# A change to a kernel

A Trainium2 kernel in raw Bass. Each change is traced through the code before it is run; then its result is given, and at the end why.

## The inputs

From the reference program:

~~~python
D_MODEL = 1024
BATCH = 1
SEQ = 512
DEPTH = 2
CHUNK = 64
N_MIXERS = 4
Q_BLOCK = 128
EPS = 1e-6
SUBLN_EPS = 1e-5
NEG = -1e30
N_BUCKETS = 32
MAX_DISTANCE = 128
N_ATT_HEADS = 8
DA_HEADS = N_ATT_HEADS
DA_DIM = D_MODEL // (2 * DA_HEADS)
DA_VDIM = 2 * DA_DIM
CONV_WIDTH = 31
SA_HEADS = N_ATT_HEADS
SA_DIM = D_MODEL // SA_HEADS
SA_LATENT = 256
IDX_HEADS = 8
IDX_DIM = 64
TOPK_MAX = 256
SA_QBLOCK = 64
SA_IN = D_MODEL + SA_LATENT + IDX_HEADS * IDX_DIM + IDX_DIM + IDX_HEADS
SG_CHUNK = 128
SG_WIDTH = 2 * D_MODEL
SG_GROUPS = 8
FFN_DIM = 2816
FFN_CONV = 3
kernel_name = "hybrid_streaming_interleaved_trunk"
~~~

The reference program's inputs, by name, type and shape:

~~~text
x: float32 [1, 512, 1024]
c: float32 [1, 1024]
rel_table: float32 [32, 8]
ada_w: float32 [2, 1024, 6144]
ada_b: float32 [2, 6144]
norm_g: float32 [2, 2, 1024]
final_g: float32 [1024]
da_w_in: float32 [1, 1024, 3072]
da_lam: float32 [1, 4, 64]
da_subln_g: float32 [1, 128]
da_w_out: float32 [1, 1024, 1024]
cv_w_pw1: float32 [1, 1024, 2048]
cv_b_pw1: float32 [1, 2048]
cv_w_dw: float32 [1, 31, 1024]
cv_b_dw: float32 [1, 1024]
cv_ln_g: float32 [1, 1024]
cv_ln_b: float32 [1, 1024]
cv_w_pw2: float32 [1, 1024, 1024]
cv_b_pw2: float32 [1, 1024]
sa_w_in: float32 [0, 1024, 1864]
sa_kv_g: float32 [0, 256]
sa_w_uk: float32 [0, 256, 8, 128]
sa_w_uv: float32 [0, 256, 8, 128]
sa_w_out: float32 [0, 1024, 1024]
sg_w_in: float32 [0, 1024, 4096]
sg_b_in: float32 [0, 4096]
sg_ln_g: float32 [0, 2048]
sg_ln_b: float32 [0, 2048]
sg_w_s: float32 [0, 8, 128, 128]
sg_b_s: float32 [0, 8, 128]
sg_w_out: float32 [0, 2048, 1024]
sg_b_out: float32 [0, 1024]
ff_w_up: float32 [2, 1024, 5632]
ff_w_dw: float32 [2, 3, 5632]
ff_b_dw: float32 [2, 5632]
ff_w_down: float32 [2, 2816, 1024]
~~~

## The kernel

This version passes the check below. Parts that the changes do not touch are left out, as marked.

~~~python
from contextlib import ExitStack
from math import exp
import numpy as np
import concourse.bass as bass
from concourse import mybir
F32 = mybir.dt.float32
F32R = mybir.dt.float32r
ALU = mybir.AluOpType
ACT = mybir.ActivationFunctionType
P = 128
D = 1024
S = 512
DK = D // P
HEADS = 8
HD = D // (2 * HEADS)
QT = S // P
CHUNK = 64
FF = 2816
FM = FF // P
TAPS = 31
N_BUCKETS = 32
# ... lines 22 to 28 left out
RELS_PAD = 640
DOWN_K = (8, 7, 7)
TRI = (0, 1, 3, 6, 10)
PARAMS = {}
PARAM_COLS = 0
# ... lines 34 to 36 left out
    PARAMS[_name] = PARAM_COLS
    PARAM_COLS += _n
class Phase:
# ... lines 40 to 44 left out
    def after(self, per_group, groups):
        return Phase(self.group + self.groups, self.tile + self.per_group * self.groups, per_group, groups)
HEAD = Phase(0, 0, 3, HEADS)
# ... lines 48 to 88 left out
def trunk(nc, w_tiles, ada_w, params, x_in, consts, table, lam, scratch, out):
    with ExitStack() as ctx:
# ... lines 91 to 102 left out
        prm = sb("prm", [P, PARAM_COLS])
        mod = sb("mod", [P, 96])
        gain = sb("gain", [P, 4, DK])
        small = sb("small", [P, 64])
        cact = sb("cact", [P, DK])
        gated_bias = sb("gated_bias", [P, DK])
        ident = sb("ident", [P, P])
        ones = sb("ones", [P, P])
# ... lines 111 to 138 left out
        bias = sb("bias", [P, HEADS, S])
# ... lines 140 to 148 left out
        tables = at("tables", [P, RELS_PAD + 2 * P], F32, o_base)
        onehot, flip, mask = (tables[0:N_BUCKETS, 0:RELS_PAD], tables[:, RELS_PAD:RELS_PAD + P],
                              tables[:, RELS_PAD + P:RELS_PAD + 2 * P])
        o_at = o_base + 4 * (RELS_PAD + 2 * P)
        v_even = at("v_even", [P, S], F32, offset_of["v_hi"])
        v_odd = at("v_odd", [P, S], F32, offset_of["v_lo"])
        tab = at("tab", [N_BUCKETS, HEADS], F32, o_at)
        rel_rows = at("rel_rows", [HEADS, RELS_PAD], F32, o_at + 64)
        lam_t = at("lam_t", [P, 4, HD], F32, o_at + 64 + 4 * RELS_PAD)
        lam_p = at("lam_p", [P, 2, HD], F32, o_at + 64 + 4 * RELS_PAD + 16 * HD)
        first_sums = (acc[:], v_t[:], v_even[:], v_odd[:])
# ... lines 160 to 164 left out
        ada_first = [at(f"ada_first{p}", [P, 2, S], F32, o) for p, o in enumerate(homes_of_pieces)]
# ... lines 166 to 173 left out
        acc_p = sb("acc_p", [P, 2, S])
        prod = sb("prod", [P, PRODS, S])
        sig = sb("sig", [P, S])
        diag = sb("diag", [P, 2, pe_taps_of(DK - 1), P])
        delta = sb("delta", [P, S])
        rstd = sb("rstd", [P, S])
        dev_sq = sb("dev_sq", [P, DK, S])
# ... lines 181 to 187 stand in the diff
        ACC_B, ACC_A, TAPS_PE, SHIFT_AT = 4, 5, 6, 7
        SUM_AT, SQ_AT = 0, 1
        DELTA_AT, RSTD_AT, SILU_AT = 4, 5, 6
        params_in, consts_in = sem("params_in"), sem("consts_in")
        x_landed = [sem(f"x_landed{n}") for n in range(4)]
        raw_landed = [sem("raw_landed0"), sem("raw_landed1")]
        ada_first_landed = [sem(f"ada_first_landed{n}") for n in range(16)]
        lam_in, first_sum = sem("lam_in"), sem("first_sum")
# ... lines 196 to 214 left out
        o_copied, o_squared, ms_read, o_inv = sem("o_copied"), sem("o_squared"), sem("ms_read"), sem("o_inv")
# ... lines 216 to 221 left out
        ada_mm = sem("ada_mm")
        q_done, k_done, sc_done, pt_done = sem("q_done"), sem("k_done"), sem("sc_done"), sem("pt_done")
        o_done, ms_done, ysum_mm, dsq_mm = sem("o_done"), sem("ms_done"), sem("ysum_mm"), sem("dsq_mm")
        dve_step = sem("dve_step")
        dve_setup = sem("dve_setup")
        ada_used = sem("ada_used")
        sq_added = sem("sq_added")
        t_ready, h_ready = sem("t_ready"), sem("h_ready")
        sc_read = sem("sc_read")
        pt_read = sem("pt_read")
# ... lines 232 to 239 left out
        def col(name, n=0):
            if isinstance(n, int):
                return prm[:, PARAMS[name] + n:PARAMS[name] + n + 1]
            return prm[:, bass.ds(n + PARAMS[name], 1)]
        def mcol(n):
            return mod[:, n:n + 1] if isinstance(n, int) else mod[:, bass.ds(n, 1)]
# ... lines 246 to 253 left out
        EPS5, NEG_LAM, SUB_G, EPS6, LSUM, LEXP, TABLE = 0, 1, 2, 3, 4, 6, 50
        GATE_COL = 40
        NM, SM, RS = 8, 16, 24
        def sm(n, k=1):
            return small[:, n:n + k]
# ... lines 259 to 261 left out
                return 2 + 3 * l
            return 3 * (l // pg) + l % pg
        def z_of(i, mp):
            w = P * (i + 1)
            at_ = 2 * P * TRI[i] + mp * w
            return z[:, at_:at_ + w]
        PT0, SC0 = 2 + HEADS, 4
# ... lines 269 to 283 stand in the diff
            sp.dma_start(prm[:], params).then_inc(params_in, 16)
            def load_tile(ph, i, l):
                pg = ph.per_group
                if not (isinstance(i, int) and ph.tile + 2 * pg * i + l < 2):
                    sp.wait_ge(lo_done, lin(i, ph.tile + l - 1, 2 * pg))
                words = ph.chunks(l % pg) * P
                buf = (ph.tile + l) % 2
                sp.dma_start(w_raw[:, buf].rearrange("p k n -> p (k n)")[:, 0:words],
# ... lines 292 to 312 stand in the diff
                    sp.wait_ge(ada_used, lin(it, 2 * (16 + 4 * c + n - 1), 16))
                sp.dma_start(ada_buf[:, n % 2].rearrange("p k n -> p (k n)"), piece(ada_w, lin(it, 16 + 4 * c + n, 8)))\
                  .then_inc(ada_landed[n % 2], 16)
            with sp.Fori(0, 3) as it:
                for c in range(2):
                    for n in range(4):
                        if n < 3:
                            load_tile(HEAD_FROM_2, it, 3 * c + n)
                        load_ada(it, c, n)
            for c in range(2):
                for n in range(4):
                    if n < 2:
                        load_tile(OUT, 0, 2 * c + n)
                    load_ada(3, c, n)
            for l in range(4):
                load_tile(OUT, 1, l)
            def load_mid(i, n):
                sp.wait_ge(ada_used, lin(i, 2 * (4 * MID_CH + n - 1), 8))
                sp.dma_start(ada_mid[:, n % 2].rearrange("p k n -> p (k n)"), piece(ada_w, lin(i, 4 * MID_CH + n, 4)))\
                  .then_inc(ada_mid_landed[n % 2], 16)
            def load_late(i, n):
                sp.wait_ge(ada_used, lin(i, 2 * (4 * LATE_CH + n - 3), 8))
                sp.dma_start(ada_late[:, n].rearrange("p k n -> p (k n)"), piece(ada_w, lin(i, 4 * LATE_CH + n, 4)))\
                  .then_inc(ada_late_landed[n], 16)
            for l in range(4):
                load_tile(UP0, 0, l)
            sp.wait_ge(h_ready, 2 * DK)
            with sp.Fori(1, MID + 1) as i:
                for c in range(2):
                    for l in (2 * c, 2 * c + 1):
                        load_tile(UP0, i, l)
                    for n in (2 * c, 2 * c + 1):
                        load_mid(i - 1, n)
            with sp.Fori(MID + 1, UP0.bodies) as i:
# ... lines 347 to 350 left out
            sp.wait_ge(used, DOWN0.group)
# ... lines 352 to 362 left out
            for ph in (PW2, UP1, DOWN1):
                with sp.Fori(0, ph.bodies) as i:
                    for l in range(2 * ph.per_group):
                        load_tile(ph, i, l)
            for m in range(DK):
                sp.wait_ge(t_ready, 4 * DK + m + 1)
                sp.dma_start(out[:, m], x[:, m]).then_inc(store, 16)
            sp.wait_ge(store, 16 * DK)
        @block.gpsimd
        def _(pool):
            nc.gpsimd.memset(ones[:], 1.0).then_inc(ones_ready, 1)
            def lo_tile(ph, i, l):
                pg = ph.per_group
                pool.wait_ge(hi_done, lin(i, ph.tile + l + 1, 2 * pg))
                slot, k = slot_of(ph, i, l), ph.chunks(l % pg)
                nc.gpsimd.tensor_tensor(w_lo[:, slot, 0:k], w_raw[:, (ph.tile + l) % 2, 0:k],
                                        f(w_hi[:, slot, 0:k]), ALU.subtract).then_inc(lo_done, 1)
            def conv_part(i, c):
# ... lines 381 to 383 left out
                nc.gpsimd.tensor_tensor(acc_p[:, c], prod[:, b % PRODS], prod[:, (b + 1) % PRODS],
                                        ALU.add).then_inc(pool_conv, 2)
                for n in range(2, POOL_TAPS):
                    pool.wait_ge(prod_ready, lin(i, b + n + 1, 2 * POOL_TAPS))
                    pool.wait_ge(pool_conv, lin(i, b + n, 2 * POOL_TAPS))
                    nc.gpsimd.tensor_tensor(acc_p[:, c], acc_p[:, c], prod[:, (b + n) % PRODS],
                                            ALU.add).then_inc(pool_conv, 1)
            def bias_copy(g, par):
                nc.gpsimd.tensor_copy(tmps[par][:], tile_of(bias, g)).then_inc(bias_ready, 1)
            def mask_add(h):
                pool.wait_ge(pt_read, 3 + h)
                nc.gpsimd.tensor_tensor(bias[:, h, S - P:S], bias[:, h, S - P:S], mask, ALU.add)\
                  .then_inc(mask_done, 1)
            for l in range(5):
                lo_tile(HEAD, 0, l)
            for h in range(2):
# ... lines 400 to 407 stand in the diff
            with pool.Fori(0, 3) as it:
                for c in range(2):
                    for j in range(3):
                        lo_tile(HEAD_FROM_2, it, 3 * c + j)
                    pool.wait_ge(sc_read, lin(it, SC0 + 8 * (c + 1), 16))
                    bias_copy(lin(it, c + 2, 2), c)
            for i in range(OUT.bodies):
                for l in range(4):
                    lo_tile(OUT, i, l)
            for ph in (UP0, DOWN0):
                with pool.Fori(0, ph.bodies) as i:
                    for l in range(2 * ph.per_group):
                        lo_tile(ph, i, l)
            for l in range(4):
                lo_tile(PW1, 0, l)
            with pool.Fori(0, PW1.bodies - 1) as i:
                for c in range(2):
                    for l in (2 * c, 2 * c + 1):
                        lo_tile(PW1_FROM_2, i, l)
                    conv_part(i, c)
            for c in range(2):
                for l in (2 * c, 2 * c + 1):
                    lo_tile(PW2, 0, l)
# ... lines 431 to 435 left out
            for l in range(4):
                lo_tile(PW2, 1, l)
            for ph in (UP1, DOWN1):
                with pool.Fori(0, ph.bodies) as i:
                    for l in range(2 * ph.per_group):
                        lo_tile(ph, i, l)
# ... lines 442 to 449 stand in the diff
                pg = ph.per_group
                t = ph.tile + l
                act.wait_ge(raw_landed[t % 2], lin(i, 16 * (t // 2 + 1), 16 * pg))
                slot, k = slot_of(ph, i, l), ph.chunks(l % pg)
                nc.scalar.activation(w_hi[:, slot, 0:k], w_raw[:, t % 2, 0:k], ACT.Copy).then_inc(hi_done, 1)
            def slots_free(ph, i, c):
                act.wait_ge(used, lin(i, ph.group + c - 1, 2))
            def split_group(ph, i, c):
                slots_free(ph, i, c)
                for j in range(ph.per_group):
                    split_tile(ph, i, ph.per_group * c + j)
            def load_table(function):
                nc.scalar.activation(sm(TABLE), ones[:, 0:1], function)
            def inverse_rms(n):
                act.wait_ge(sq_added, DK * (n + 1))
# ... lines 465 to 472 stand in the diff
                    act.wait_ge(sq_added, m - 1)
                nc.scalar.activation(tmps[m % 2][:] if m else psum[:, FIRST_SQ], x[:, m], ACT.Square)\
                  .then_inc(sq_ready, 1)
            act.wait_ge(first_sum, 1)
            act.wait_ge(dve_step, 2)
# ... lines 478 to 493 stand in the diff
                act.wait_ge(pt_read, 2)
# ... lines 495 to 514 stand in the diff
                    return
                for m in range(DK):
                    hi_of_h(n, m)
                    if m == 2:
                        slots_free(then, 0, 1)
                    if m in (2, 4):
                        split_tile(then, 0, then.per_group + (m - 2) // 2)
            def qk_hi_of(it, c, par):
                act.wait_ge(q_done, lin(it, c + 1, 2))
# ... lines 524 to 534 stand in the diff
            def o_high(m):
                act.wait_ge(o_normed, m + 2)
                nc.scalar.activation(h_hi[:, m], o_t[:, m], ACT.Copy).then_inc(h_hi_ready, 1)
            def attend_act(it, c, splits, next_qk, highs=False):
                def exp_of(i, mp):
                    act.wait_ge(sc_read, lin(it, SC0 + 8 * c + 2 * i + mp + 1, 16))
                    if mp and i:
                        act.wait_ge(p_ready, lin(it, 4 * c + i, 8))
                    to = psum[:, OB, 0:P * (i + 1)] if mp else z_of(i, mp)
                    nc.scalar.activation(to, z_of(i, mp), ACT.Exp, bias=sm(NM + 2 * i + mp), scale=-1.0,
                                         accum_out=sm(SM + 2 * i + mp)).then_inc(exps, 1)
                def pt_hi_of(i):
                    act.wait_ge(pt_done, lin(it, PT0 + 5 * c + 2 + i, 10))
                    nc.scalar.activation(pt_hi[:, 0:i + 1, P * i:P * (i + 1)],
                                         psum[:, PT + (i + 1) % 2, 0:P * (i + 1)].rearrange("p (j q) -> p j q", q=P),
                                         ACT.Copy).then_inc(pt_hi_done, 1)
                def high(m):
                    if highs and m + EARLY < HEADS - 1:
# ... lines 553 to 557 left out
                act.wait_ge(pt_done, lin(it, PT0 + 5 * c + 1, 10))
                nc.scalar.activation(v_hi[:].rearrange("p j d -> p (j d)"), psum[:, PT],
                                     ACT.Copy).then_inc(v_hi_done, 1)
                high(1)
                if splits:
                    split_tile(*splits.pop(0))
# ... lines 564 to 588 left out
                nc.scalar.activation(tile_of(o_t, lin(it, c, 2)), psum[:, OB], ACT.Copy).then_inc(o_copied, 1)
# ... lines 590 to 597 left out
                nc.scalar.activation(o_sq[:], psum[:, OB], ACT.Ln, bias=sm(EPS5),
                                     scale=1.0 / (2 * HD)).then_inc(ms_read, 1)
                act.wait_ge(ms_read, lin(it, c + 2, 2))
                nc.scalar.activation(o_sq[:], o_sq[:], ACT.Exp, scale=-0.5).then_inc(o_inv, 1)
# ... lines 602 to 632 left out
            def up_phase(ph, then, layer):
                def group(i, c, nxt):
# ... lines 635 to 649 left out
                    nc.scalar.activation(tile_of(a_hi, m), psum[:, 2 * c], ACT.Copy).then_inc(a_hi_done, 1)
# ... lines 651 to 666 left out
            def conv_group(i, c, nxt, beside=()):
# ... lines 668 to 670 left out
                nc.scalar.activation(sig[:], psum[:, 2 * c + 1], ACT.Sigmoid,
                                     bias=col("b_pw1", lin(i, DK + c, 2))).then_inc(sig_ready, 1)
# ... lines 673 to 680 left out
                for n in range(POOL_TAPS):
# ... lines 682 to 685 left out
                    if n == 0:
                        nc.scalar.activation(prod[:, b % PRODS], u_pad[:, c, n:n + S], ACT.Identity,
                                             bias=col("b_dw", lin(i, c, 2)), scale=tap).then_inc(prod_ready, 1)
# ... lines 689 to 714 left out
            nc.scalar.activation(psum[:, DELTA_AT], delta[:], ACT.Copy).then_inc(delta_copied, 1)
            act.wait_ge(var_ready, 1)
            nc.scalar.activation(rstd[:], rstd[:], ACT.Ln, bias=sm(EPS6)).then_inc(log_ready, 1)
            act.wait_ge(log_ready, 4)
            nc.scalar.activation(psum[:, RSTD_AT], rstd[:], ACT.Exp, scale=-0.5).then_inc(ln_rstd, 1)
            load_table(ACT.Silu)
            for m in range(DK):
# ... lines 722 to 725 left out
                nc.scalar.activation(at_, y[:, m], ACT.Silu, bias=col("ln_b", m)).then_inc(ln_silu, 1)
                act.wait_ge(ln_silu, m + 1)
                nc.scalar.activation(h_hi[:, m], at_, ACT.Copy).then_inc(h_hi_ready, 1)
# ... lines 729 to 734 left out
        def _(pe):
            def mm3(dst, slot, k, rhs_hi, rhs_lo, first, last):
                nc.tensor.matmul(dst, w_hi[:, slot, k], rhs_hi, start=first, stop=False)
                nc.tensor.matmul(dst, w_hi[:, slot, k], rhs_lo, start=False, stop=False)
                return nc.tensor.matmul(dst, w_lo[:, slot, k], rhs_hi, start=False, stop=last)
            def weights_ready(ph, i, c, tiles):
                pe.wait_ge(lo_done, lin(i, ph.tile + ph.per_group * c + tiles, 2 * ph.per_group))
            def ada_product(bank, *totals):
                for j in range(4):
                    for n, total in enumerate(totals):
                        last = nc.tensor.matmul(psum[:, bank, j:j + 1], total[:, P * j:P * (j + 1)], ones[:, 0:1],
                                                start=(n == 0), stop=(n == len(totals) - 1))
                last.then_inc(ada_mm, 1)
            def square_sum(n, last):
                first = DK * (n + 1) - last
                pe.wait_ge(sq_added, first)
                nc.tensor.matmul(psum[:, OB], ones[:], rms[:], start=True, stop=False)
                for m in range(DK - last, DK):
                    pe.wait_ge(sq_ready, DK * n + m + 1)
                    nc.tensor.matmul(psum[:, OB], ones[:], tmps[m % 2][:], start=False,
                                     stop=(m == DK - 1)).then_inc(sq_added, 1)
# ... lines 756 to 788 stand in the diff
                             start=True, stop=True).then_inc(pt_done, 1)
            def first_qk(k):
                pe.wait_ge(h_ready, k + 1)
                q_last = mm3(psum[:, 0], 0, k, h_hi[:, k], h_lo[:, k], k == 0, k == DK - 1)
                if k == DK - 1:
                    q_last.then_inc(q_done, 1)
                k_last = mm3(psum[:, 1], 1, k, h_hi[:, k], h_lo[:, k], k == 0, k == DK - 1)
# ... lines 796 to 801 left out
            weights_ready(HEAD, 0, 0, 2)
            first_qk(0)
            first_qk(1)
            weights_ready(HEAD, 0, 0, 3)
            pe.wait_ge(pt_read, 2)
            first_v(0)
            first_v(1)
# ... lines 809 to 814 stand in the diff
                turn_bias(h)
            for k in range(4, DK):
                first_qk(k)
                if k < DK - 1:
                    turn_bias(k - 2)
            for k in range(4, DK):
# ... lines 821 to 826 stand in the diff
                i2 = it if base + c < 2 else it + 1
                weights_ready(ph, i2, cc, 2)
                pe.wait_ge(qk_lo, lin(it, 2 * (c + base), 4))
                for k in range(DK):
                    q_last = mm3(psum[:, 0], 3 * cc, k, h_hi[:, k], h_lo[:, k], k == 0, k == DK - 1)
                    if k == DK - 1:
# ... lines 833 to 846 left out
            def attention_steps(it, c):
                def scores(i):
# ... lines 849 to 851 left out
                    for mp in range(2):
                        pe.wait_ge(sc_read, lin(it, SC0 + 8 * c + 2 * i + mp - 1, 16))
# ... lines 854 to 860 left out
                def entry_free(e):
                    pe.wait_ge(pt_read, lin(it, PT0 + 6 * c + e - 1, 12))
                def turn_v():
                    pe.wait_ge(v_copied, lin(it, c + 1, 2))
                    entry_free(0)
                    for j in range(QT):
                        last = nc.tensor.transpose(psum[:, PT, P * j:P * (j + 1)], v_t[:, P * j:P * (j + 1)], ident[:])
                    last.then_inc(pt_done, 1)
                def turn_p(i):
                    pe.wait_ge(p_ready, lin(it, 4 * c + i + 1, 8))
                    entry_free(1 + i)
                    for j in range(i + 1):
                        last = nc.tensor.transpose(psum[:, PT + (i + 1) % 2, P * j:P * (j + 1)],
                                                   z_of(i, 0)[:, P * j:P * (j + 1)], ident[:])
                    last.then_inc(pt_done, 1)
                def output():
                    pe.wait_ge(pt_read, lin(it, PT0 + 6 * c + 5, 12))
                    pe.wait_ge(ms_read, lin(it, c + 1, 2))
                    for j in range(QT):
# ... lines 880 to 882 left out
                        last = nc.tensor.matmul(dst, v_lo[:, j], pt_hi[:, j, P * j:S], start=False, stop=(j == QT - 1))
                    last.then_inc(o_done, 1)
                def ada():
                    pe.wait_ge(ada_used, lin(it, 8 * (CH0 + c + 1), 16))
                    entry_free(5)
                    ada_product(PT + 1, acc[:])
                def mean_square():
                    pe.wait_ge(o_squared, lin(it, c + 1, 2))
                    nc.tensor.matmul(psum[:, OB], ones[:], o_sq[:], start=True, stop=True).then_inc(ms_done, 1)
# ... lines 892 to 898 left out
            def out_chunk(c, k):
# ... lines 900 to 902 left out
                for j in range(2):
                    last = mm3(psum[:, 2 * c + j], 3 * c + j, k, h_hi[:, k], h_lo[:, k], k == 0, k == DK - 1)
                if k == DK - 1:
                    last.then_inc(used, 1)
            pe.wait_ge(qk_lo, 2 * HEADS)
            chunks = {0: ((0, 0),), 1: ((0, 1),), 2: ((0, 2),), 3: ((0, 3),), 5: ((0, 4),), 7: ((0, 5), (0, 6)),
                      10: ((1, 0), (1, 1)), 12: ((1, 2),), 14: (), 15: tuple((1, k) for k in range(3, 7))}
            for gap, steps in sorted(attention_steps(3, 1).items()):
                for step in steps if gap != 14 else ():
                    step()
                for c, k in chunks[gap]:
                    if (c, k) == (1, 0):
                        pe.wait_ge(sc_read, SC0 + 8 * HEADS)
# ... lines 916 to 919 left out
            def pair(ph, i, c, ready=None, beside=()):
                weights_ready(ph, i, c, 2)
                for k in range(DK):
                    if ready is not None:
                        pe.wait_ge(h_ready, ready + k + 1)
                    for j in range(2):
                        last = mm3(psum[:, 2 * c + j], slot_of(ph, i, 2 * c + j), k, h_hi[:, k], h_lo[:, k],
# ... lines 927 to 930 left out
                last.then_inc(used, 1)
# ... lines 932 to 944 left out
            def down(ph, layer):
                def group(i, c):
                    weights_ready(ph, i, c, 3)
                    n = 0
                    for j in range(3):
                        for k in range(DOWN_K[j]):
                            if isinstance(i, int) and i == 0 and c == 0:
                                pe.wait_ge(act_ready, FM * layer + n + 1)
                            last = mm3(psum[:, 2 * c], 3 * c + j, k, a_hi[:, n], a_lo[:, n], n == 0, n == FM - 1)
                            n += 1
                    last.then_inc(used, 1)
# ... lines 956 to 962 left out
            def late_ada(total, first, n):
                pe.wait_ge(ada_used, lin(n, 8 * (first + 1), 8))
                pe.wait_ge(sc_read, lin(n, LATE0 + first - MID_CH, 1))
# ... lines 966 to 988 left out
            def pe_taps(t):
# ... lines 990 to 993 left out
                for n in range(pe_taps_of(t)):
                    tap = POOL_TAPS + n
                    last = nc.tensor.matmul(psum[:, TAPS_PE], diag[:, t % 2, n], u_pad[:, t % 2, tap:tap + S],
                                            start=(n == 0), stop=(n == pe_taps_of(t) - 1))
                last.then_inc(taps_mm, 1)
            def shift_sum(m):
                pe.wait_ge(y_ready, m + 3)
                last = nc.tensor.matmul(psum[:, SHIFT_AT], ones[:], y[:, m], start=(m == 0),
                                        stop=(m == SHIFT_TILES - 1))
                if m == SHIFT_TILES - 1:
                    last.then_inc(ysum_mm, 1)
            def dev_sums(n):
# ... lines 1006 to 1010 left out
                if m >= SHIFT_TILES:
                    last = nc.tensor.matmul(psum[:, SUM_AT], ones[:], y[:, m], start=(n == 0), stop=(n == DK - 1))
                if n == DK - 1:
                    last.then_inc(ysum_mm, 1)
# ... lines 1015 to 1043 left out
        def _(dve):
            own = Count()
            V = nc.vector
            V.memset(sm(EPS5), SUBLN_EPS).then_inc(dve_step, own.tick())
            V.memset(sm(EPS6), EPS).then_inc(dve_step, own.tick())
            def lambda_sums():
                dve.wait_ge(lam_in, 16)
                dve.wait_ge(params_in, 16)
                V.tensor_tensor(lam_p[:], lam_t[:, 0:4:2], lam_t[:, 1:4:2], ALU.mult).then_inc(dve_step, own.tick())
                dve.wait_ge(dve_step, own.now())
                V.reduce_sum(sm(LSUM, 2), lam_p[:], mybir.AxisListType.X).then_inc(dve_setup, 1)
                V.tensor_scalar(sm(SUB_G), col("subln_g"), 1.0 - LAMBDA_INIT, None, ALU.mult).then_inc(o_normed, 1)
            def add_squares(n, buf):
                dve.wait_ge(sq_ready, n)
                V.tensor_tensor(rms[:], rms[:], tmps[buf][:], ALU.add).then_inc(sq_added, 1)
            dve.wait_ge(dve_step, own.now())
            def ada_part(buf, k, total, first_at):
                scalar = cact[:, k:k + 1]
                if k == 0:
                    V.tensor_scalar(total, buf, scalar, None, ALU.mult).then_inc(ada_used, 1)
                else:
                    dve.wait_ge(ada_used, first_at)
                    V.scalar_tensor_tensor(out=total, in0=buf, scalar=scalar, in1=total,
                                           op0=ALU.mult, op1=ALU.add).then_inc(ada_used, 1)
            def first_squares():
                for m in range(1, DK):
                    dve.wait_ge(sq_ready, m + 1)
                    if m >= 2:
                        dve.wait_ge(sq_added, m)
                    V.tensor_tensor(rms[:] if m == DK - 1 else psum[:, FIRST_SQ], psum[:, FIRST_SQ], tmps[m % 2][:],
                                    ALU.add).then_inc(sq_added, 2 if m == 1 else 1)
            def first_chunk(ch):
                mine = [k for k in range(DK) if k not in PE_PARTS[ch]]
# ... lines 1077 to 1096 stand in the diff
                g = PARAMS["norm_g"] + lo
                V.scalar_tensor_tensor(out=gain[:, 0, lo:lo + 4], in0=mod[:, DK + lo:DK + lo + 4], scalar=1.0,
                                       in1=prm[:, g:g + 4], op0=ALU.add, op1=ALU.mult).then_inc(dve_step, own.tick())
                dve.wait_ge(dve_step, own.now())
            def gain_of(n, lo, hi):
                s, g = SHIFT[n] + DK, PARAMS["norm_g"] + DK * n
                V.tensor_scalar(gain[:, n, lo:hi], mod[:, s + lo:s + hi], 1.0, None, ALU.add)\
                 .then_inc(dve_step, own.tick())
                dve.wait_ge(dve_step, own.now())
                V.tensor_tensor(gain[:, n, lo:hi], gain[:, n, lo:hi], prm[:, g + lo:g + hi], ALU.mult)\
                 .then_inc(dve_step, own.tick())
                dve.wait_ge(dve_step, own.now())
            def norm_tiles(n, lo, hi):
                for m in range(lo, hi + 1):
                    if m < hi:
                        if m >= (3 if n else 2):
                            dve.wait_ge(h_ready, HI_AT[n] + m - (2 if n else 1))
                        V.scalar_tensor_tensor(out=turn(n, m), in0=x[:, m], scalar=gain[:, n, m:m + 1],
                                               in1=psum[:, OB],
                                               op0=ALU.mult, op1=ALU.mult).then_inc(t_ready, 1)
                    if m > lo:
                        dve.wait_ge(h_hi_ready, HI_AT[n] + m)
                        V.scalar_tensor_tensor(out=h_lo[:, m - 1], in0=turn(n, m - 1),
                                               scalar=mod[:, SHIFT[n] + m - 1:SHIFT[n] + m],
                                               in1=f(h_hi[:, m - 1]), op0=ALU.add, op1=ALU.subtract)\
                         .then_inc(h_ready, 1)
            first_squares()
# ... lines 1124 to 1130 stand in the diff
            norm_tiles(0, 0, DK // 2)
# ... lines 1132 to 1137 stand in the diff
            dve.wait_ge(ms_read, 1)
            V.tensor_tensor(sm(NEG_LAM), sm(LEXP + 1), sm(LEXP), ALU.subtract).then_inc(dve_step, own.tick())
            dve.wait_ge(dve_step, own.now())
            V.tensor_scalar(sm(NEG_LAM), sm(NEG_LAM), -LAMBDA_INIT, None, ALU.add).then_inc(dve_step, own.tick())
            def norm(n):
                if n < 4:
                    gain_of(n, 0, DK)
# ... lines 1145 to 1148 left out
                for m in range(DK):
                    V.scalar_tensor_tensor(out=x[:, m], in0=x[:, m], scalar=col("final_g", m),
                                           in1=psum[:, OB], op0=ALU.mult, op1=ALU.mult).then_inc(t_ready, 1)
            def qk_lo_of(it, c, par):
                dve.wait_ge(qk_hi, lin(it, 2 * c + 1, 4))
                V.scalar_tensor_tensor(out=q_lo[:, par], in0=psum[:, 0], scalar=HD ** -0.5, in1=f(q_hi[:, par]),
                                       op0=ALU.mult, op1=ALU.subtract).then_inc(qk_lo, 1)
# ... lines 1156 to 1158 left out
            def logits(it, c, i):
# ... lines 1160 to 1162 left out
                V.memset(sm(GATE_COL + QT * (c % 2) + i), 0.0).then_inc(dve_step, own.tick())
                for mp in range(2):
                    w = P * (i + 1)
                    V.tensor_tensor_reduce(z_of(i, mp), psum[:, SC + mp, 0:w],
                                           tmps[c % 2][:, S - w:S], -1.0, HUGE, ALU.add, ALU.min,
                                           sm(NM + 2 * i + mp)).then_inc(sc_read, 1)
# ... lines 1169 to 1171 left out
            def attend(it, c, next_qk, lows=False):
                def mix(i):
                    dve.wait_ge(exps, lin(it, 8 * c + 2 * i + 2, 16))
                    V.reciprocal(sm(RS + 2 * i, 2), sm(SM + 2 * i, 2)).then_inc(dve_step, own.tick())
# ... lines 1176 to 1180 left out
                    V.scalar_tensor_tensor(out=z_of(i, 0), in0=z_of(i, 0), scalar=sm(RS + 2 * i), in1=e1,
                                           op0=ALU.mult, op1=ALU.add).then_inc(p_ready, 1)
                def pt_lo_of(i):
                    dve.wait_ge(pt_hi_done, lin(it, 4 * c + i + 1, 8))
                    cols = slice(P * i, P * (i + 1))
                    V.tensor_tensor(pt_lo[:, 0:i + 1, cols],
                                    psum[:, PT + (i + 1) % 2, 0:P * (i + 1)].rearrange("p (j q) -> p j q", q=P),
                                    f(pt_hi[:, 0:i + 1, cols]), ALU.subtract).then_inc(pt_read, 1)
# ... lines 1189 to 1200 left out
                V.tensor_tensor(v_lo[:].rearrange("p j d -> p (j d)"), psum[:, PT],
                                f(v_hi[:].rearrange("p j d -> p (j d)")), ALU.subtract).then_inc(pt_read, 1)
# ... lines 1203 to 1222 left out
                def rest_of_ada():
                    ada(3)
                    dve.wait_ge(ada_mm, lin(it, CH0 + c + 1, 2))
# ... lines 1226 to 1229 left out
                    V.tensor_tensor(to, psum[:, PT + 1, 0:4], ab, ALU.add).then_inc(pt_read, 1)
# ... lines 1231 to 1239 left out
                V.scalar_tensor_tensor(out=o_g, in0=o_g, scalar=sm(SUB_G), in1=o_sq[:],
                                       op0=ALU.mult, op1=ALU.mult).then_inc(o_normed, 1)
# ... lines 1242 to 1262 left out
            def residual(i, c, ph, base, per_group, gate, last=False):
                dve.wait_ge(used, lin(i, ph.group + c + 1, 2))
                for j in range(per_group):
                    n = per_group * c + j
                    xt = tile_of(x, lin(i, n, 2 * per_group))
                    V.scalar_tensor_tensor(out=xt, in0=psum[:, 2 * c + j], scalar=mcol(lin(i, gate + n, 2 * per_group)),
                                           in1=xt, op0=ALU.mult, op1=ALU.add).then_inc(x_done, 1)
# ... lines 1270 to 1278 left out
            def late_out(first, n):
                dve.wait_ge(ada_mm, lin(n, first + 1, 1))
# ... lines 1281 to 1284 left out
                V.tensor_tensor(to, psum[:, 4, 0:4], ab, ALU.add).then_inc(sc_read, 1)
            def up(layer):
                def group(i, c):
# ... lines 1288 to 1290 left out
                    V.scalar_tensor_tensor(out=g[:, 1:S], in0=psum[:, 2 * c, 0:S - 1], scalar=w[1], in1=g[:, 1:S],
                                           op0=ALU.mult, op1=ALU.add).then_inc(dve_step, own.tick())
                    dve.wait_ge(pad_ready, lin(i, 2 * (FM * layer + c) + 2, 4))
                    V.scalar_tensor_tensor(out=v[:, 1:S], in0=psum[:, 2 * c + 1, 0:S - 1], scalar=w[5],
                                           in1=v[:, 1:S], op0=ALU.mult, op1=ALU.add).then_inc(dve_step, own.tick())
                    dve.wait_ge(dve_step, own.now(back=1))
                    V.scalar_tensor_tensor(out=g[:, 2:S], in0=psum[:, 2 * c, 0:S - 2], scalar=w[0], in1=g[:, 2:S],
                                           op0=ALU.mult, op1=ALU.add).then_inc(conv_g, 1)
                    dve.wait_ge(dve_step, own.now())
                    V.scalar_tensor_tensor(out=v[:, 2:S], in0=psum[:, 2 * c + 1, 0:S - 2], scalar=w[4],
                                           in1=v[:, 2:S], op0=ALU.mult, op1=ALU.add).then_inc(taps_done, 1)
                    dve.wait_ge(silu_done, lin(i, FM * layer + c + 1, 2))
                    dve.wait_ge(taps_done, lin(i, FM * layer + c + 1, 2))
                    V.tensor_tensor(psum[:, 2 * c], psum[:, 2 * c], v, ALU.mult).then_inc(gated, 1)
# ... lines 1305 to 1352 left out
            V.tensor_tensor(gated_bias[:], mod[:, GATE[2]:GATE[2] + DK],
                            prm[:, PARAMS["b_pw2"]:PARAMS["b_pw2"] + DK], ALU.mult).then_inc(dve_step, own.tick())
            norm(2)
            for m in range(DK):
                V.tensor_scalar(x[:, m], x[:, m], gated_bias[:, m:m + 1], None, ALU.add).then_inc(dve_step, own.tick())
# ... lines 1358 to 1360 left out
            def first_merge(t):
                dve.wait_ge(pool_conv, POOL_TAPS * (t + 1))
                dve.wait_ge(dve_step, own.now())
                V.tensor_tensor(y[:, t], psum[:, ACC_A], acc_p[:, t % 2], ALU.add).then_inc(dve_step, own.tick())
            def second_merge(t, back):
                dve.wait_ge(dve_step, own.now(back=back))
                V.tensor_tensor(y[:, t], psum[:, ACC_B], y[:, t], ALU.add).then_inc(dve_step, own.tick())
            def last_merge(t, back):
                dve.wait_ge(taps_mm, t + 1)
                dve.wait_ge(dve_step, own.now(back=back))
                V.tensor_tensor(y[:, t], psum[:, TAPS_PE], y[:, t], ALU.add).then_inc(y_ready, 1)
            def conv(t):
# ... lines 1373 to 1375 left out
                V.scalar_tensor_tensor(out=u_pad[:, c, TAPS - 1:], in0=psum[:, 2 * c], scalar=col("b_pw1", t),
                                       in1=sig[:], op0=ALU.add, op1=ALU.mult).then_inc(u_ready, 1)
# ... lines 1378 to 1398 left out
                for n in range(TAPS - 3, POOL_TAPS + pe_taps_of(t) - 1, -1):
                    total = psum[:, ACC_A if n % 2 == 0 else ACC_B]
                    dve.wait_ge(dve_step, own.now(back=1))
                    V.scalar_tensor_tensor(out=total, in0=u_pad[:, c, n:n + S], scalar=w[n], in1=total,
                                           op0=ALU.mult, op1=ALU.add).then_inc(dve_step, own.tick())
# ... lines 1404 to 1415 left out
            V.tensor_scalar(delta[:], psum[:, SUM_AT], 1.0 / D, None, ALU.mult).then_inc(delta_ready, 1)
            dve.wait_ge(delta_ready, 1)
            V.tensor_tensor(rstd[:], delta[:], delta[:], ALU.mult).then_inc(dve_step, own.tick())
            dve.wait_ge(dsq_mm, DK)
            dve.wait_ge(dve_step, own.now())
            V.scalar_tensor_tensor(out=rstd[:], in0=psum[:, SQ_AT], scalar=1.0 / D, in1=rstd[:],
                                   op0=ALU.mult, op1=ALU.subtract).then_inc(var_ready, 1)
# ... lines 1423 to 1427 left out
            for m in range(DK + 1):
                if m >= DK // 2:
                    dve.wait_ge(pool_mean, min(m, DK - 1) - DK // 2 + 1)
                if m < DK:
                    V.scalar_tensor_tensor(out=y[:, m], in0=y[:, m], scalar=col("ln_g", m), in1=psum[:, RSTD_AT],
                                           op0=ALU.mult, op1=ALU.mult).then_inc(ln_t, 1)
# ... lines 1434 to 1450 left out
def bucket(rel):
    n, half = abs(rel), N_BUCKETS // 2
# ... lines 1453 to 1510 left out
~~~

## The check

Each version is built for the chip and then run in the instruction-level simulator with its race detector on. The run must end, and the outputs must be finite and agree with the reference within bounds. A version can fail by a data race, a semaphore race, a deadlock, NaN or inf, wrong values, a read of memory that it has not written, or a refusal by the build. The simulator fills memory that was never written with NaN and refuses most reads of bytes that still belong to an earlier tile. The race detector takes semaphore waits and drains, with what follows from them, as order. Queue order serves between TensorE's matmuls and transposes, except in the row-tile case below; on another engine it does not order a compute instruction's write after an earlier compute instruction's read, whatever the distance. It also counts as data races, when nothing orders them, two engines on one PSUM bank and 32-partition quadrant, reads included; two matmuls from different row tiles of one tiling mode into one bank and quadrant; and two Pool instructions in which different Q7 cores both read or both write the same 16 partitions, the cores being counted from each operand's start partition. A wait on an engine's compute instruction covers its earlier compute instructions. Most reads of SBUF or PSUM bytes last written under another tensor's name are refused, padding included.

## Change 1, to the kernel above

~~~diff
--- before.py
+++ after.py
@@ -181,7 +181,8 @@
         assert cursor[0] <= end
         psum = ctx.enter_context(nc.psum_tensor("psum", [P, 8, S], F32))
         SC, PT, OB = 3, 5, 7
-        FIRST_TURNS, FIRST_SQ, FIRST_SUM, FIRST_OUT, FIRST_BIAS = (4, 5), 4, 5, 3, 6
+        FIRST_TURNS, FIRST_SQ, FIRST_SUM, FIRST_OUT, TABLE_AT = (4, 5), 4, 5, 3, 6
+        BIAS_AT = (3, 6, 3, 6, 3, 6, 6, 6)
         WARM = 3
         def turn(n, m):
             return psum[:, 4 + m % 3] if n else psum[:, FIRST_TURNS[m % 2]]
@@ -269,15 +270,15 @@
         CH0 = 4
         FIRST_COL = S // 2
         def first_to(ch, j):
-            if PE_PARTS[ch]:
+            if ch < 2:
                 return psum[:, j, FIRST_COL + ch:FIRST_COL + ch + 1]
-            n = FIRST_COL + 4 * (ch % 2) + j
-            return psum[:, FIRST_OUT, n:n + 1]
+            n = FIRST_COL + 4 * (ch - 2) + j
+            return psum[:, FIRST_OUT if ch < 4 else TABLE_AT, n:n + 1]
         def first_outs(half):
-            if PE_PARTS[2 * half]:
+            if half == 0:
                 return psum[:, 0:4, FIRST_COL:FIRST_COL + 2].rearrange("p j c -> p c j")
             return psum[:, FIRST_OUT, FIRST_COL:FIRST_COL + 8].rearrange("p (c j) -> p c j", c=2)
-        PE_PARTS = ((1, 3, 5), (1, 3, 5), (), ())
+        PE_PARTS = ((1, 3, 5), (1, 3, 5), (), (0, 1, 2, 3, 4, 5))
         block = ctx.enter_context(nc.Block())
         @block.sync
         def _(sp):
@@ -292,21 +293,26 @@
                              piece(w_tiles, lin(i, ph.tile + l, 2 * pg))[:, 0:words]).then_inc(raw_landed[buf], 16)
             def load_first(p):
                 sp.dma_start(ada_first[p][:].rearrange("p k n -> p (k n)"), ada_w[p]).then_inc(ada_first_landed[p], 16)
+            for n in range(4):
+                sp.dma_start(x[:, 2 * n:2 * n + 2], x_in[:, 2 * n:2 * n + 2]).then_inc(x_landed[n], 16)
+            for p in range(4):
+                load_first(p)
             for t in range(2):
                 load_tile(HEAD, 0, t)
-            for n in range(4):
-                sp.dma_start(x[:, 2 * n:2 * n + 2], x_in[:, 2 * n:2 * n + 2]).then_inc(x_landed[n], 16)
-            for p in range(8):
+            for p in range(4, 8):
                 load_first(p)
             sp.dma_start(tables[:], consts[:, 0:RELS_PAD + 2 * P]).then_inc(consts_in, 16)
             load_tile(HEAD, 0, 2)
             for p in range(8, 16):
                 load_first(p)
+            sp.dma_start(lam_t[:].rearrange("p a d -> p (a d)"), lam.partition_broadcast(P)).then_inc(lam_in, 16)
+            for t in range(3, 5):
+                load_tile(HEAD, 0, t)
             sp.wait_ge(rel_out, 16)
             sp.dma_start(bias[:], bass.AP(scratch.tensor, 0, [[1, P], [RELS_PAD, HEADS], [1, S]]))\
               .then_inc(rel_back, 16)
-            for t in range(3, 6):
-                load_tile(HEAD, 0, t)
+            sp.dma_start(ident[:], consts[:, RELS_PAD + 2 * P:RELS_PAD + 3 * P]).then_inc(consts_in, 16)
+            load_tile(HEAD, 0, 5)
             sp.wait_ge(ada_mm, 1)
             def load_ada(it, c, n):
                 if not (isinstance(it, int) and it == 0 and c == 0 and n < 2):
@@ -400,8 +406,7 @@
                 mask_add(h)
                 pool.wait_ge(mask_done, h + 1)
                 bias_copy(h, h)
-                if h == 0:
-                    lo_tile(HEAD, 0, 5)
+            lo_tile(HEAD, 0, 5)
             for h in range(2, HEADS):
                 mask_add(h)
             pool.wait_ge(mask_done, HEADS)
@@ -442,8 +447,6 @@
         @block.scalar
         def _(act):
             act.dma_start(tab[:], table).then_inc(consts_in, 16)
-            act.dma_start(ident[:], consts[:, RELS_PAD + 2 * P:RELS_PAD + 3 * P]).then_inc(consts_in, 16)
-            act.dma_start(lam_t[:].rearrange("p a d -> p (a d)"), lam.partition_broadcast(P)).then_inc(lam_in, 16)
             act.wait_ge(params_in, 16)
             nc.scalar.activation(cact[:], prm[:, PARAMS["c"]:PARAMS["c"] + DK], ACT.Silu).then_inc(act_setup, 1)
             def split_tile(ph, i, l):
@@ -465,8 +468,6 @@
                 nc.scalar.activation(rms[:], psum[:, OB], ACT.Ln, bias=sm(EPS6), scale=1.0 / D).then_inc(log_ready, 1)
                 act.wait_ge(log_ready, n + 1 if n < 3 else n + 2)
                 nc.scalar.activation(psum[:, OB], rms[:], ACT.Exp, scale=-0.5).then_inc(rms_ready, 1)
-            for l in range(2):
-                split_tile(HEAD, 0, l)
             for m in range(DK):
                 act.wait_ge(x_landed[m // 2], 16)
                 if m >= 3:
@@ -478,16 +479,15 @@
             nc.scalar.activation(rms[:], psum[:, OB], ACT.Ln, bias=sm(EPS6), scale=1.0 / D).then_inc(log_ready, 1)
             act.wait_ge(log_ready, 1)
             nc.scalar.activation(psum[:, OB], rms[:], ACT.Exp, scale=-0.5).then_inc(rms_ready, 1)
-            act.wait_ge(dve_setup, 1)
-            nc.scalar.activation(sm(LEXP, 2), sm(LSUM, 2), ACT.Exp).then_inc(ms_read, 1)
-            split_tile(HEAD, 0, 2)
+            for l in range(2):
+                split_tile(HEAD, 0, l)
             def hi_of_h(n, m):
                 act.wait_ge(t_ready, 8 * n + m + 1)
                 nc.scalar.activation(h_hi[:, m], turn(n, m), ACT.Identity,
                                      bias=mod[:, SHIFT[n] + m:SHIFT[n] + m + 1]).then_inc(h_hi_ready, 1)
             def rel_rows_out():
                 act.wait_ge(pt_done, 1)
-                nc.scalar.activation(rel_rows[:, 0:S], psum[0:HEADS, FIRST_BIAS, :], ACT.Copy).then_inc(pt_read, 1)
+                nc.scalar.activation(rel_rows[:, 0:S], psum[0:HEADS, TABLE_AT, :], ACT.Copy).then_inc(pt_read, 1)
                 act.wait_ge(pt_done, 2)
                 nc.scalar.activation(rel_rows[:, S:RELS_PAD], psum[0:HEADS, 2, 0:RELS_PAD - S], ACT.Copy)\
                   .then_inc(pt_read, 1)
@@ -495,20 +495,20 @@
                 act.dma_start(scratch, rel_rows[:]).then_inc(rel_out, 16)
             def bias_turned(h):
                 act.wait_ge(pt_done, 3 + h)
-                nc.scalar.activation(bias[:, h], psum[:, FIRST_BIAS], ACT.Copy).then_inc(pt_read, 1)
-            for m in range(2):
-                hi_of_h(0, m)
+                nc.scalar.activation(bias[:, h], psum[:, BIAS_AT[h]], ACT.Copy).then_inc(pt_read, 1)
+            hi_of_h(0, 0)
+            split_tile(HEAD, 0, 2)
+            hi_of_h(0, 1)
             rel_rows_out()
             for m in range(2, DK // 2):
                 hi_of_h(0, m)
-            bias_turned(0)
-            split_tile(HEAD, 0, 3)
+            for l in range(3, 5):
+                split_tile(HEAD, 0, l)
+            act.wait_ge(dve_setup, 1)
+            nc.scalar.activation(sm(LEXP, 2), sm(LSUM, 2), ACT.Exp).then_inc(ms_read, 1)
             for m in range(DK // 2, DK):
                 hi_of_h(0, m)
-                if m < DK - 1:
-                    bias_turned(m - DK // 2 + 1)
-                if m == DK // 2 + 1:
-                    split_tile(HEAD, 0, 4)
+                bias_turned(m - DK // 2)
             def norm_act(n, then=None):
                 inverse_rms(n)
                 if n == 4:
@@ -524,11 +524,11 @@
                 nc.scalar.activation(q_hi[:, par], psum[:, 0], ACT.Copy, scale=HD ** -0.5).then_inc(qk_hi, 1)
                 act.wait_ge(k_done, lin(it, c + 1, 2))
                 nc.scalar.activation(k_hi[:, par], psum[:, 1], ACT.Copy).then_inc(qk_hi, 1)
-            split_tile(HEAD, 0, 5)
             bias_turned(4)
             qk_hi_of(0, 0, 0)
             for h in range(5, HEADS):
                 bias_turned(h)
+            split_tile(HEAD, 0, 5)
             def copy_v(it, c):
                 act.wait_ge(used, lin(it, c + 1, 2))
                 nc.scalar.activation(v_t[:], psum[:, 2], ACT.Copy).then_inc(v_copied, 1)
@@ -756,33 +756,49 @@
             def keep_warm(n):
                 with pe.Fori(0, n):
                     nc.tensor.matmul(psum[:, WARM, 0:P], ones[:], ones[:], start=True, stop=True)
+            def first_part(ch, k, j):
+                nc.tensor.matmul(first_to(ch, j), ada_first[4 * ch + k // 2][:, k % 2, P * j:P * (j + 1)],
+                                 cact[:, k:k + 1], start=(k == PE_PARTS[ch][0]),
+                                 stop=(ch == 3 and k == PE_PARTS[ch][-1]))
             def first_parts(ch):
                 for k in PE_PARTS[ch]:
                     pe.wait_ge(ada_first_landed[4 * ch + k // 2], 16)
                     for j in range(4):
-                        nc.tensor.matmul(first_to(ch, j), ada_first[4 * ch + k // 2][:, k % 2, P * j:P * (j + 1)],
-                                         cact[:, k:k + 1], start=(k == PE_PARTS[ch][0]), stop=False)
+                        first_part(ch, k, j)
+            def last_parts():
+                for j in range(4):
+                    for k in PE_PARTS[3]:
+                        if j == 0:
+                            pe.wait_ge(ada_first_landed[12 + k // 2], 16)
+                        first_part(3, k, j)
             def first_product(ch):
                 pe.wait_ge(ada_used, 8 * (ch + 1))
                 for j in range(4):
-                    last = nc.tensor.matmul(first_to(ch, j), first_sums[ch][:, P * j:P * (j + 1)], ones[:, 0:1],
-                                            start=not PE_PARTS[ch], stop=True)
+                    last = nc.tensor.matmul(first_to(ch + ch // 3, j), first_sums[ch][:, P * j:P * (j + 1)],
+                                            ones[:, 0:1], start=ch >= 2, stop=True)
                 last.then_inc(ada_mm, 1)
             def turn_bias(h):
                 if h == 0:
                     pe.wait_ge(rel_back, 16)
-                pe.wait_ge(pt_read, 2 + h)
-                nc.tensor.matmul(psum[:, FIRST_BIAS], flip, bias[:, h], start=True, stop=True).then_inc(pt_done, 1)
+                if h < 2:
+                    pe.wait_ge(sc_read, 3 + h)
+                pe.wait_ge(pt_read, 1 + h if h < 6 else 2 + h)
+                nc.tensor.matmul(psum[:, BIAS_AT[h]], flip, bias[:, h], start=True, stop=True).then_inc(pt_done, 1)
+            def stay_warm(n):
+                with pe.Fori(0, n):
+                    nc.tensor.matmul(psum[:, TABLE_AT, 0:P], ones[:], ones[:], start=True, stop=True)
             pe.wait_ge(ones_ready, 1)
+            stay_warm(36)
             pe.wait_ge(act_setup, 1)
             first_parts(0)
             pe.wait_ge(sq_added, DK)
             nc.tensor.matmul(psum[:, OB], ones[:], rms[:], start=True, stop=True).then_inc(first_sum, 1)
+            stay_warm(10)
             first_product(0)
             first_parts(1)
             first_product(1)
-            pe.wait_ge(consts_in, 48)
-            nc.tensor.matmul(psum[0:HEADS, FIRST_BIAS, :], tab[:], onehot[:, 0:S], start=True, stop=True)\
+            pe.wait_ge(consts_in, 32)
+            nc.tensor.matmul(psum[0:HEADS, TABLE_AT, :], tab[:], onehot[:, 0:S], start=True, stop=True)\
               .then_inc(pt_done, 1)
             pe.wait_ge(sc_read, 2)
             nc.tensor.matmul(psum[0:HEADS, 2, 0:RELS_PAD - S], tab[:], onehot[:, S:RELS_PAD],
@@ -809,6 +825,7 @@
             for k in range(2, 4):
                 first_qk(k)
                 first_v(k)
+            last_parts()
             first_product(2)
             first_product(3)
             for h in range(2):
@@ -821,6 +838,7 @@
                 first_v(k)
                 if k < DK - 1:
                     turn_bias(k + 1)
+            pe.wait_ge(consts_in, 48)
             def head_products(it, c, steps, base=0):
                 h = lin(it, c + base, 2)
                 ph, cc = HEAD, (c + base) % 2
@@ -1077,20 +1095,27 @@
                 for k, after in zip(mine, mine[1:] + [DK]):
                     dve.wait_ge(ada_first_landed[4 * ch + k // 2], 16)
                     part, scalar = ada_first[4 * ch + k // 2][:, k % 2], cact[:, k:k + 1]
-                    if k or ch:
+                    if k == mine[0]:
+                        if ch:
+                            dve.wait_ge(ada_used, DK * ch)
+                        V.tensor_scalar(psum[:, FIRST_SUM], part, scalar, None, ALU.mult).then_inc(ada_used, after)
+                    else:
                         dve.wait_ge(ada_used, DK * ch + k)
-                    if k == 0:
-                        V.tensor_scalar(psum[:, FIRST_SUM], part, scalar, None, ALU.mult).then_inc(ada_used, after - k)
-                    else:
                         V.scalar_tensor_tensor(out=first_sums[ch] if after == DK else psum[:, FIRST_SUM], in0=part,
                                                scalar=scalar, in1=psum[:, FIRST_SUM], op0=ALU.mult,
                                                op1=ALU.add).then_inc(ada_used, after - k)
             def first_out(half):
                 def two(t, at_, step):
                     return t[:, at_:at_ + 2 * step].rearrange("p (a b) -> p a b", a=2)[:, :, 0:4]
-                dve.wait_ge(ada_mm, 2 * (half + 1))
+                dve.wait_ge(ada_mm, 2 + half)
                 V.tensor_tensor(two(mod, DK // 2 * half, DK), first_outs(half),
-                                two(prm, PARAMS["ada_b"] + DK // 2 * half, DK), ALU.add).then_inc(sc_read, 2)
+                                two(prm, PARAMS["ada_b"] + DK // 2 * half, DK), ALU.add).then_inc(sc_read, 1 if half else 2)
+                if half:
+                    dve.wait_ge(ada_mm, 4)
+                    dve.wait_ge(sc_read, 3)
+                    last = mod[:, DK + DK // 2:2 * DK]
+                    V.tensor_tensor(last, last, psum[:, TABLE_AT, FIRST_COL + 8:FIRST_COL + 12],
+                                    ALU.add).then_inc(sc_read, 1)
             def first_gain(half):
                 lo = DK // 2 * half
                 dve.wait_ge(sc_read, 2 * (half + 1))
@@ -1124,7 +1149,6 @@
             dve.wait_ge(act_setup, 1)
             first_chunk(0)
             first_chunk(1)
-            lambda_sums()
             first_out(0)
             first_gain(0)
             dve.wait_ge(rms_ready, 1)
@@ -1132,6 +1156,7 @@
             dve.wait_ge(h_ready, DK // 2)
             first_chunk(2)
             first_chunk(3)
+            lambda_sums()
             first_out(1)
             first_gain(1)
             norm_tiles(0, DK // 2, DK)
~~~

### Trace

1. Hunks in order.
- Names: `TABLE_AT` is bank 6, `BIAS_AT` alternates banks 3 and 6 for heads 0 to 5, then stays in bank 6.
- `first_to`, `first_outs`, `PE_PARTS`: chunk 3 gets PE parts 0 to 5 in bank 3; its product goes to bank 6.
- sync: x and pieces 0 to 3 come first; lam and ident move here (`lam_in`, `consts_in`); tiles 3 and 4 precede the `rel_out` wait.
- gpsimd: `lo_tile(HEAD, 0, 5)` follows both bias copies.
- scalar: its ident and lam DMAs go; splits 0 to 5, the LEXP exponential and `bias_turned` move.
- tensor: `first_part`, `last_parts`, `stay_warm`; new `turn_bias` waits; `consts_in` 32, then 48.
- vector: `first_chunk` handles a first k other than 0; `first_out(1)` gains an add; `lambda_sums` moves.

2. Can `consts_in` 32 be met by the wrong DMAs? Three add 16: tab (scalar queue), tables and ident (sync). Ident is issued after `sp.wait_ge(rel_out, 16)`. That store follows both `rel_rows` copies, whose matmuls follow `pe.wait_ge(consts_in, 32)`. So 32 can only mean tab plus tables. The later wait for 48 precedes `head_products` and the transposes that read ident. Closed.

3. Start-up, looking for a cycle. Sync loads x, pieces 0-3, tiles 0 and 1, pieces 4-7 and tables without waiting. `load_tile(HEAD, 0, 2)` then needs `lo_done` 1, hence split 0.
Split 0 now follows the squares, `first_sum`, Ln and Exp. `first_sum` needs `first_parts(0)` (pieces 0, 1, 2) and `sq_added` 8, both from data already loaded. Split 0, lo 0 and tile 2 follow.
Pieces 8-15 and lam come next; tile 3 needs `lo_done` 2 and tile 4 needs 3, supplied by splits 0, 1 and 2. No cycle.

4. ACT after that: `hi_of_h(0, 0)` needs `t_ready` 1. DVE reaches it through chunks 0 and 1 and `ada_mm` 2, which PE supplies. Split 2 has tile 2. `rel_rows_out` needs `pt_done` 2; PE waits `sc_read` 2, given by `first_out(0)`.
After h tiles 2 and 3 and splits 3 and 4, ACT waits `dve_setup` 1. DVE gets there after `h_ready` 4, chunks 2 and 3, and `lam_in`; none needs a later ACT instruction. Closed.

5. Second-half order. PE: `first_qk(2)`, `first_qk(3)`, `last_parts`, products 2 and 3, turns 0 and 1. DVE `first_out(1)` then lets `t_ready` 5 rise.
ACT alternates `hi_of_h(0, m)` with bias m-4. Bias 2 needs `pt_done` 5: `first_qk(4)` needs `h_ready` 5, which needs h tile 4, already converted. Bias 3 needs `first_qk(5)`, hence h tile 5, also done. `hi_of_h(0, 7)` needs `t_ready` 8, DVE waiting `h_ready` 6: tile 5, done. Closed.
Split 5 comes after bias 7. Pool stops at lo 5 until then, but turns 4 to 7 wait only on ACT reads and no mask. `load_tile(HEAD, 0, 5)` needs `lo_done` 4. No cycle.

6. `ada_used`. Chunk 0, mine = 0, 2, 4, 6, 7: the increments are 2, 2, 2, 1, 1, total 8. Chunk 2: eight of 1, total 24. Chunk 3, mine = 6, 7: wait 24, add 7 to 31; wait 31, add 1 to 32, written to `first_sums[3]`. `first_product(3)` waits 32. The first operation of each chunk after 0 waits `DK * ch`, so bank 5 reuse is ordered.

7. Accumulation bits. The Trainium skill's PSUM page says that a start matmul clears the bits of the whole bank in its quadrants. Would chunk 3's four columns in bank 3 wreck each other? `last_parts` runs j outside and k inside, so columns 260 to 263 each finish before the next start. Product 2 starts columns 256 to 259 only after, and data stays. Product 3 uses bank 6, columns 264 to 267, each single. Chunks 0 and 1 use a separate bank per j; `stay_warm(10)` falls inside chunk 0's open groups but in bank 6, and `first_sum` is bank 7. Closed.

8. Chunk 3's sum. `first_outs(1)` reads 256 to 263, giving mod columns 4-7 and 12-15 with the bias parameter. The second add takes `mod[:, 12:16]` plus bank 6 264 to 267, after `ada_mm` 4 and `sc_read` 3, so its own read-after-write is ordered. `sc_read` goes 2, 3, 4; `first_gain(1)` waits 4, and SC0 is still 4. One PSUM input: legal.

9. Bank conflicts. `first_out(1)` reads bank 3 at `ada_mm` 3, after `last_parts` and product 2; product 3 is in bank 6. Product 3 against ACT's table read: PE earlier waited `pt_read` 2. `last_parts` against DVE's read of bank 3 in `first_out(0)`: `sc_read` 2 came first.
Turn 0 (bank 3) waits `sc_read` 3, turn 1 (bank 6) `sc_read` 4. Turn 2 waits `pt_read` 3 = bias 0; turn 3 waits 4 = bias 1; turn 4 waits 5; turn 5 waits 6 = bias 3. Turns 6 and 7 wait 8 and 9 = biases 5 and 6, both bank 6. The later scores in bank 3 follow `pt_read` 9, covering bias 4; `turn_p(0)` in bank 6 waits `pt_read` 10 = bias 7. Closed.

10. `stay_warm` against the table matmul in bank 6: 128 rows against `tab`'s 32, with queue order only between them. Is that across row tiles? Both start at row 0 and the modes differ, and the TensorE page says that matmuls start and complete in program order. It does not look like two row tiles of one mode; a small doubt remains.

11. Memory reuse. PE now reads pieces 12 to 14, which DVE used to read. `last_parts` waits each landing. ACT's `q_hi` write waits `q_done` and DVE's later writes follow PE results, so both come after `last_parts`. Splits 3 and 4, however, no longer wait for bias 0; this matters only if a piece lives in those weight slots. `homes_of_pieces` is left out, so this is undecided.

12. `lambda_sums` after the chunks: `own` counts in trace order, ACT's `dve_step` 2 still means the two memsets, and `ms_read` 1 is met before DVE waits for it. `o_normed` still gets its first increment there. Closed.

13. Weighing: no printed line fails. The riskiest new access is the bias turns through bank 3, closed by `pe.wait_ge(sc_read, 3 + h)` and `pe.wait_ge(pt_read, 1 + h if h < 6 else 2 + h)`. The remaining risks are the unseen piece homes and the row-tile question, both possible data races. The forecast is a pass.

Verdict before the run: it passes the check (chance of passing: 76 in 100).

### Result

The version passed the check. It also gave the right result on a Trainium2 chip.

## Why change 1 passed

A near version failed with a data race:

~~~text
PsumBankConflict: PSUM bank conflict (core 0): DVE READ(psum) and the earlier PE WRITE(psum) both use PSUM bank 3, partitions 0-31, and nothing orders them: the earlier instruction is PE instruction #149 and engine DVE is only synchronized with PE instructions through #145.
Prior Instruction I-2891 :  PE Matmult out=[dt.float32@psum_set+1803:[[4096, 128], [1, 1]]] in=[dt.float32@ones_57_set:[[128, 128], [1, 1]], dt.float32@v_odd_87_set+384:[[512, 128], [1, 128]]] start_tensor_calc=True stop_tensor_calc=True tile_size=(128, 128) tile_position=(0, 0)  update:S[ada_mm]++1
[cut]
~~~

From that version to this one:

~~~diff
--- before.py
+++ after.py
@@ -183,5 +183,5 @@
         SC, PT, OB = 3, 5, 7
         FIRST_TURNS, FIRST_SQ, FIRST_SUM, FIRST_OUT, TABLE_AT = (4, 5), 4, 5, 3, 6
-        BIAS_AT = (6, 3, 6, 3, 6, 3, 6, 6)
+        BIAS_AT = (3, 6, 3, 6, 3, 6, 6, 6)
         WARM = 3
         def turn(n, m):
@@ -274,5 +274,5 @@
                 return psum[:, j, FIRST_COL + ch:FIRST_COL + ch + 1]
             n = FIRST_COL + 4 * (ch - 2) + j
-            return psum[:, FIRST_OUT, n:n + 1]
+            return psum[:, FIRST_OUT if ch < 4 else TABLE_AT, n:n + 1]
         def first_outs(half):
             if half == 0:
@@ -781,7 +781,7 @@
                 if h == 0:
                     pe.wait_ge(rel_back, 16)
-                if h == 1:
-                    pe.wait_ge(sc_read, 4)
-                pe.wait_ge(pt_read, 1 + h if h < HEADS - 1 else 2 + h)
+                if h < 2:
+                    pe.wait_ge(sc_read, 3 + h)
+                pe.wait_ge(pt_read, 1 + h if h < 6 else 2 + h)
                 nc.tensor.matmul(psum[:, BIAS_AT[h]], flip, bias[:, h], start=True, stop=True).then_inc(pt_done, 1)
             def stay_warm(n):
@@ -1115,5 +1115,5 @@
                     dve.wait_ge(sc_read, 3)
                     last = mod[:, DK + DK // 2:2 * DK]
-                    V.tensor_tensor(last, last, psum[:, FIRST_OUT, FIRST_COL + 8:FIRST_COL + 12],
+                    V.tensor_tensor(last, last, psum[:, TABLE_AT, FIRST_COL + 8:FIRST_COL + 12],
                                     ALU.add).then_inc(sc_read, 1)
             def first_gain(half):
~~~

The tightest place is `first_out(1)`. Its first add waits only `ada_mm` 3, that is, product 2, and reads bank 3 through `first_outs(1)` while TensorE may still run product 3, which raises `ada_mm` to 4. `psum[:, FIRST_OUT if ch < 4 else TABLE_AT, n:n + 1]` keeps this right: `first_product(3)` calls `first_to(4, j)`, so it writes bank 6, columns 264 to 267. The second add waits `ada_mm` 4 and reads the same columns of `TABLE_AT`.

In the near version both lines said `FIRST_OUT`. Its message fits: 1803 = 3 × 512 + 267, the last column of product 3, with `v_odd` as stationary operand and `ada_mm` incremented. DVE was synchronized through #145 and the write is #149, four matmuls later. The DVE instruction is not printed; it is likely the first add.

The deciding rule, in the check's text, the message and the Trainium skill's PSUM page, goes by bank and 32-partition quadrant, so disjoint columns do not help. By that page the two accesses would collide on a chip too if they overlapped in time; no chip run of the near version is shown.

The trace in hindsight. The forecast was right. Step 9 decided it: "after `last_parts` and product 2; product 3 is in bank 6" is the separation that the near version lacked. Step 7 had counted product 3's columns 264 to 267, and step 8 the waits of the second add.

Step 13 ranked the bias turns as riskiest, while the near version broke at product 3's bank, which step 9 had already closed.

Step 11 rested on the left-out `homes_of_pieces`, and step 10 left a row-tile doubt. The pass settles both for the checker: no race was reported.

To carry over. When a reader is released after an earlier matmul group while a later group is still running, check that the later group's output lies in another PSUM bank than the one being read, not merely in other columns of it.
